# A change to a kernel

A Trainium2 kernel in Tile for eight cores. Each change is traced through the code before it is run; then its result is given, and at the end why.

## The inputs

From the reference program:

~~~python
D_MODEL = 1024
BATCH = 1
SEQ = 128
DEPTH = 1
DEC_BATCH = 1
DEC_SEQ = 256
PAST_LEN = 128
GRID_W = 64
D_CONV = D_MODEL
D_RNN = D_MODEL
N_RNN_HEADS = 8
RNN_HEAD_DIM = D_RNN // N_RNN_HEADS
CONV_MIX_W = 3
CONV_MIX_LEFT = 1
RNN_CONV_W = 4
RNN_CONV_LEFT = 2
RG_C = 8.0
N_GROUPS = 4
EXPERTS_PER_GROUP = 8
N_EXPERTS = N_GROUPS * EXPERTS_PER_GROUP
TOP_K = 2
D_EXPERT = 512
EPS = 1e-6
D_IN = 3 * D_CONV + 2 * D_RNN + 2 * D_MODEL
IN_SPLITS = (D_CONV, 2 * D_CONV, 3 * D_CONV, 3 * D_CONV + D_RNN, 3 * D_CONV + 2 * D_RNN,
             3 * D_CONV + 2 * D_RNN + D_MODEL)
F32 = jnp.float32
kernel_name = 'hybrid_conv_rglru_hmoe_diffusion_step'
~~~

The reference program's inputs, by name, type and shape, before any split over the cores:

~~~text
x_prompt: bfloat16 [1, 128, 1024]
x_sample: bfloat16 [1, 256, 1024]
state_rnn: bfloat16 [1, 1, 2, 1024]
c: bfloat16 [1, 1024]
c_ctx: bfloat16 [1024]
w_ada: bfloat16 [1, 1024, 6144]
b_ada: bfloat16 [1, 6144]
g_norm1: bfloat16 [1, 1024]
g_norm2: bfloat16 [1, 1024]
w_in: bfloat16 [1, 1024, 7168]
conv_w: bfloat16 [1, 3, 1024]
w_conv_out: bfloat16 [1, 1024, 1024]
rnn_conv_w: bfloat16 [1, 4, 1024]
rnn_conv_b: bfloat16 [1, 1024]
w_gate_a: bfloat16 [1, 2, 8, 128, 128]
b_gate_a: bfloat16 [1, 2, 1024]
w_gate_x: bfloat16 [1, 2, 8, 128, 128]
b_gate_x: bfloat16 [1, 2, 1024]
lam: bfloat16 [1, 2, 1024]
w_rnn_out: bfloat16 [1, 1024, 1024]
w_o: bfloat16 [1, 1024, 1024]
w_router_group: bfloat16 [1, 1024, 4]
b_router_group: bfloat16 [1, 4]
w_router_expert: bfloat16 [1, 1024, 32]
b_router_expert: bfloat16 [1, 32]
w1: bfloat16 [1, 32, 1024, 512]
w3: bfloat16 [1, 32, 1024, 512]
w2: bfloat16 [1, 32, 512, 1024]
g_final: bfloat16 [1024]
~~~

## The kernel

This version passes the check below. Parts that the changes do not touch are left out, as marked.

~~~python
import contextlib
import concourse.bass as bass
from concourse import mybir
F32 = mybir.dt.float32
BF = mybir.dt.bfloat16
F16 = mybir.dt.float16
I32 = mybir.dt.int32
ALU = mybir.AluOpType
ACT = mybir.ActivationFunctionType
AX = mybir.AxisListType
G = [list(range(8))]
EIGHT = ("core_a", "core_b", "hbm")
T = 384
CAP = 64
EPS = 1e-6
def input_shard_spec():
    last2 = (None, None, EIGHT)
    return {
        "c": (None, EIGHT),
        "c_ctx": (EIGHT,),
        "w_ada": (None, EIGHT, None),
        "conv_w": last2,
        "rnn_conv_w": last2,
        "rnn_conv_b": (None, EIGHT),
        "w_gate_a": (None, None, EIGHT, None, None),
        "w_gate_x": (None, None, EIGHT, None, None),
        "b_gate_a": last2,
        "b_gate_x": last2,
        "lam": last2,
        "state_rnn": (None, None, None, EIGHT),
        "w_conv_out": last2,
        "w_rnn_out": last2,
        "w_o": (None, EIGHT, None),
    }
def kernel(tc, ins, outs):
    nc = tc.nc
    V, P, PE, SP = nc.vector, nc.gpsimd, nc.tensor, nc.sync
    class InOrder:
        def __init__(self, eng):
            self.eng = eng
        def __getattr__(self, name):
            fn = getattr(self.eng, name)
            return lambda *a, **k: tc.keep_in_program_order(fn(*a, **k))
    S = InOrder(nc.scalar)
    with contextlib.ExitStack() as st:
        sb = st.enter_context(tc.sbuf_pool(name="sb", bufs=1))
        ps = st.enter_context(tc.psum_pool(name="ps", bufs=8))
        def tile(shape, dt, name):
            if name in OFF_E:
                return pe.tile(list(shape), dt, name=name, offset=OFF_E[name])
            if name in OFF_R:
                return pr.tile(list(shape), dt, name=name, offset=OFF_R[name])
            return sb.tile(list(shape), dt, name=name)
        pe = st.enter_context(tc.sbuf_pool(name="pe", bufs=1))
        pr = st.enter_context(tc.sbuf_pool(name="pr", bufs=1))
        OFF_E = {"x": 14336, "wadaB": 26624, "ZA": 34816, "H2": 34816,
# ... lines 57 to 61 left out
        OFF_R = {"thr": 0, "thi": 3072, "a": 6144, "a2": 9216, "u": 12288, "xp": 15360, "xc": 16160, "hf": 17696,
# ... lines 63 to 67 left out
        def dep(later, earlier, cls=mybir.DependencyClass.NoSync):
            tc.add_manual_dep(later.ins, earlier.ins.name,
                              mybir.DependencyInfo(cls, mybir.DependencyReason.DATA), reason="order")
        DEPTH = 4
        S.preload_act_table_set("natural_log_exp_and_others")
        prev = []
        def load(out, in_, small=False):
            d = SP.dma_start(out=out, in_=in_)
            if prev:
                dep(d, prev[-1])
            prev[:] = [d]
            if small:
                return d
            if len(last) >= DEPTH:
                dep(d, last[-DEPTH], mybir.DependencyClass.Sync)
            last.append(d)
            return d
        def bank(name):
            return ps.tile([128, 512], F32, name=name, tag="bank")
        pid = SP.partition_id()
        wz = sb.tile([128, 512], F16, name="wz")
        V.memset(wz[:], 0.0)
        def warm(n, mov=None, stat=None):
            p = bank("pw")
            m = wz[:, 0:128] if mov is None else mov
            s_ = wz[:, 0:128] if stat is None else stat
            for _ in range(n):
                PE.matmul(p[0:s_.shape[-1], 0:m.shape[-1]], s_, m, start=True, stop=True)
        warm(36)
        cT = tile([128, 2], BF, "cT")
        P.dma_start(out=cT[:, 0:1], in_=ins["c_ctx"][:].unsqueeze(1))
        P.dma_start(out=cT[:, 1:2], in_=ins["c"][0, :].unsqueeze(1))
        wada = tile([128, 2048], BF, "wada")
        load(wada[:, 0:1024], ins["w_ada"][0, :, 0:1024])
        load(wada[:, 1024:2048], ins["w_ada"][0, :, 1024:2048])
        x = tile([128, 3, 1024], BF, "x")
        load(x[:, 0, :], ins["x_prompt"][0])
        load(x[:, 1, :], ins["x_sample"][0, 0:128])
        load(x[:, 2, :], ins["x_sample"][0, 128:256])
        rows = tile([16, 128], BF, "rows")
        S.dma_start(out=rows[12:14, :], in_=ins["lam"][0])
        S.dma_start(out=rows[3:7, :], in_=ins["rnn_conv_w"][0])
        S.dma_start(out=rows[7:8, :], in_=ins["rnn_conv_b"][:, :])
        ident = tile([128, 128], F16, "ident")
        P.memset(ident[:], 1.0)
        P.affine_select(out=ident[:], in_=ident[:], compare_op=ALU.is_equal, fill=0.0, base=0,
                        pattern=[[-1, 128]], channel_multiplier=1)
        identb = tile([128, 128], BF, "identb")
# ... lines 116 to 119 left out
        P.memset(one1[:], 1.0)
        rowsA = tile([56, 128], BF, "rowsA")
        P.dma_start(out=rows[8:10, :], in_=ins["b_gate_a"][0])
        P.dma_start(out=rows[10:12, :], in_=ins["b_gate_x"][0])
        P.dma_start(out=rowsA[0:48, :], in_=ins["b_ada"][0, :].rearrange("(r j) -> r j", j=128))
        P.dma_start(out=rowsA[48:56, :], in_=ins["g_norm1"][0, :].rearrange("(r j) -> r j", j=128))
        P.dma_start(out=rows[0:3, :], in_=ins["conv_w"][0])
        P.dma_start(out=rows[14:16, :], in_=ins["state_rnn"][0, 0])
        def loadk(nm, key):
            a = tile([128, 8, 128], BF, nm)
            src = ins[key][0].rearrange("(k p) j -> p k j", p=128)
            for hh in range(2):
                load(a[:, 4 * hh:4 * hh + 4], src[:, 4 * hh:4 * hh + 4])
            return a
        win = {}
        wv = ins["w_in"][0]
# ... lines 136 to 142 left out
                wadaB = tile([128, 4096], BF, "wadaB")
# ... lines 144 to 164 left out
        w1, w3, w2 = [], [], []
        def load_expert(e, parts="132"):
            for nm, lst, kk in (("w1", w1, 8), ("w3", w3, 8), ("w2", w2, 4)):
                if nm[1] not in parts:
                    continue
                a = tile([128, kk, 4096 // kk], BF, f"{nm}_{e}")
                src = ins[nm][0, bass.ds(pid + 8 * e, 1)].rearrange("o (k p) j -> p (o k) j", p=128)
                for hh in range(4):
                    load(a[:, hh * kk // 4:(hh + 1) * kk // 4], src[:, hh * kk // 4:(hh + 1) * kk // 4])
                lst.append(a)
        load_expert(0)
        load_expert(1)
        ec = tile([128, 2], F32, "ec")
        S.activation(ec[:], cT[:], ACT.Exp, scale=-1.0)
        V.tensor_scalar_add(ec[:], ec[:], 1.0)
        V.reciprocal(ec[:], ec[:])
        sil = tile([128, 2], F32, "sil")
        V.tensor_mul(sil[:], ec[:], cT[:])
        s4 = tile([128, 4], F16, "s4")
        V.tensor_copy(s4[:, 0:2], sil[:])
        V.tensor_sub(s4[:, 2:4], sil[:], s4[:, 0:2])
        pa = bank("pa")
        for j in range(16):
            PE.matmul(pa[:, 4 * j:4 * j + 4], wada[:, 128 * j:128 * j + 128], s4[:], start=True, stop=True)
        m1s = tile([128, 32], F32, "m1s")
        V.tensor_reduce(m1s[:], pa[:, 0:64].rearrange("p (j h c) -> p j c h", h=2, c=2), AX.X, ALU.add)
        m1r = tile([128, 8, 32], F32, "m1r")
        with tc.collective(replica_groups=G, shared_outs=[m1r[:]], sems=1) as cc:
            n = cc.remote_dma_broadcast_einops(m1r[:], m1s[:], remote_sem=cc.sems[0], repeat="R p f -> S p R f")
            cc.wait_inc(cc.sems[0], n, acquire=[m1r[:]])
        rowsC = tile([16, 128], BF, "rowsC")
        P.dma_start(out=rowsC[0:8, :], in_=ins["g_norm2"][0, :].rearrange("(r j) -> r j", j=128))
        P.dma_start(out=rowsC[8:16, :], in_=ins["g_final"].rearrange("(r j) -> r j", j=128))
# ... lines 198 to 200 left out
        for t in range(3):
            junk = tile([128, 1024], F32, f"junk{t}")
            if t == 1:
                V.scalar_tensor_tensor(junk[:], x[:, t, :], 1.0, x[:, t, :], ALU.mult, ALU.mult, accum_out=ss[:, t:t + 1])
            else:
                S.activation(junk[:], x[:, t, :], ACT.Square, accum_out=ss[:, t:t + 1])
        S.activation(rstd[:], ss[:], ACT.Ln, bias=epsc[:, 0:1], scale=1.0 / 1024)
        S.activation(rstd[:], rstd[:], ACT.Exp, scale=-0.5)
        for t in range(3):
            V.tensor_scalar_mul(dhi[:, t, :], ident[:], rstd[:, t:t + 1])
        warm(12, wz[:, 0:256], s4[:])
        pb = bank("pb")
        PE.matmul(pb[:, 0:56], rowsA[:], identb[0:56, 0:56], start=True, stop=True)
        pA = tile([128, 72], F32, "pA")
        V.tensor_copy(pA[:, 0:56], pb[:, 0:56])
        pb2 = bank("pb2")
        PE.matmul(pb2[:, 0:16], rows[:], identb[0:16, 0:16], start=True, stop=True)
        par = tile([128, 16], F32, "par")
        V.tensor_copy(par[:], pb2[:, 0:16])
        hbias = tile([128, 4], F32, "hbias")
        V.tensor_scalar_mul(hbias[:], par[:, 8:12], 0.5)
        taps = tile([128, 7, 128], BF, "taps")
        for k in (3, 4, 5, 6, 0, 1, 2):
            P.tensor_scalar_mul(taps[:, k, :], identb[:], par[:, k:k + 1])
        lam = par[:, 12:14]
        la = tile([128, 2], F32, "la")
        S.activation(la[:], lam, ACT.Abs)
        ex = tile([128, 2], F32, "ex")
        S.activation(ex[:], la[:], ACT.Exp, scale=-1.0)
        up = tile([128, 2], F32, "up")
        V.tensor_scalar_add(up[:], ex[:], 1.0)
        lnu = tile([128, 2], F32, "lnu")
        S.activation(lnu[:], up[:], ACT.Ln)
        dd = tile([128, 2], F32, "dd")
        V.tensor_scalar(dd[:], up[:], -1.0, 1e-30, ALU.add, ALU.max)
        V.reciprocal(dd[:], dd[:])
        V.tensor_mul(lnu[:], lnu[:], ex[:])
        V.tensor_mul(lnu[:], lnu[:], dd[:])
        nsp = tile([128, 2], F32, "nsp")
        V.tensor_scalar(nsp[:], lam, -1.0, 0.0, ALU.mult, ALU.max)
        V.tensor_add(nsp[:], nsp[:], lnu[:])
        V.tensor_scalar_mul(nsp[:], nsp[:], -8.0)
        hnsp = tile([128, 2], F32, "hnsp")
        V.tensor_scalar_mul(hnsp[:], nsp[:], 0.5)
        S.preload_act_table_set("exp_and_others")
        xp = tile([128, 389], F16, "xp")
        P.memset(xp[:], 0.0)
        cvp = tile([128, 390], F16, "cvp")
        P.memset(cvp[:], 0.0)
        mod1 = tile([128, 16, 2], F32, "mod1")
        V.tensor_reduce(mod1[:].rearrange("p j c -> p (j c)"), m1r[:].rearrange("p r f -> p f r"), AX.X, ALU.add)
        V.tensor_add(mod1[:], mod1[:], pA[:, 0:16].unsqueeze(2).to_broadcast([128, 16, 2]))
        A1 = tile([128, 8, 2], F32, "A1")
        V.scalar_tensor_tensor(A1[:], mod1[:, 8:16, :], 1.0, pA[:, 48:56].unsqueeze(2).to_broadcast([128, 8, 2]),
                               ALU.add, ALU.mult)
        hT = [tile([128, T], F16, f"hT{k}") for k in range(8)]
        for k in range(8):
# ... lines 258 to 264 left out
            else:
                V.tensor_scalar(hT[k][:, 128:384], px[:, 128:384], A1[:, k, 1:2], mod1[:, k, 1:2], ALU.mult, ALU.add)
        def seg(s, p=None, k0=0, k1=8):
            if p is None:
                p = bank(f"u{s}")
            for k in range(k0, k1):
                PE.matmul(p[:, 0:T], win[s][:, k, :], hT[k][:], start=k == 0, stop=k == 7)
            return p
# ... lines 273 to 275 left out
        pc = seg(1, None, 0, 3)
        pxc = bank("pxc")
        for c0, s0, n_ in ((0, 0, 128), (128, 130, 256)):
            for k in range(4):
                PE.matmul(pxc[:, c0:c0 + n_], taps[:, 3 + k, :], xp[:, s0 + k:s0 + k + n_], start=k == 0, stop=k == 3)
        seg(1, pc, 3, 8)
        xc16 = tile([128, T], F16, "xc16")
        S.activation(xc16[:], pxc[:, 0:T], ACT.Identity, bias=par[:, 7:8])
        xc = tile([128, T], F32, "xc")
        V.tensor_scalar_add(xc[:], pxc[:, 0:T], par[:, 7:8])
        thr = tile([128, 2, T], F32, "thr")
        thi = tile([128, 2, T], F32, "thi")
# ... lines 288 to 291 left out
        hf = tile([128, T], F32, "hf")
        hb = tile([128, T], F32, "hb")
# ... lines 294 to 298 left out
        for d in range(2):
            S.activation(thr[:, d, :], pg["r", d][:, 0:T], ACT.Tanh, bias=hbias[:, d:d + 1], scale=0.5)
            S.activation(a[:, d, :], thr[:, d, :], ACT.Exp, bias=hnsp[:, d:d + 1], scale=hnsp[:, d:d + 1])
            S.activation(thi[:, d, :], pg["i", d][:, 0:T], ACT.Tanh, bias=hbias[:, 2 + d:3 + d], scale=0.5)
            V.tensor_mul(a2[:, d, :], a[:, d, :], a[:, d, :])
            V.tensor_scalar_min(a2[:, d, :], a2[:, d, :], 1.0)
            V.scalar_tensor_tensor(u[:, d, :], thi[:, d, :], 1.0, xc[:], ALU.add, ALU.mult)
        S.preload_act_table_set("sqrt_and_others")
        for d in range(2):
            S.activation(w[:, d, :], a2[:, d, :], ACT.Sqrt, bias=one1[:, 0:1], scale=-1.0)
        S.preload_act_table_set("exp_and_others")
        za = tile([128, T], F16, "za")
        cs = tile([128, T], F32, "cs")
        S.copy(cs[:], pc[:, 0:T])
        pv = seg(2)
        def grid(ap):
            return ap.rearrange("p (r c) -> p r c", r=4)
        V.tensor_mul(cvp[:, 1:129], pv[:, 0:128], cs[:, 0:128])
        V.tensor_mul(grid(cvp[:, 130:390])[:, :, 0:64], grid(pv[:, 128:384]), grid(cs[:, 128:384]))
        pbb = seg(0)
        bs = tile([128, T], F32, "bs")
        S.copy(bs[:], pbb[:, 0:T])
        pcv = bank("pcv")
        for k in range(3):
            PE.matmul(pcv[:, 0:128], taps[:, k, :], cvp[:, k:k + 128], start=k == 0, stop=k == 2)
        for k in range(3):
            PE.matmul(pcv[:, 128:384], taps[:, k, :], grid(cvp[:, 129:389])[:, :, k:k + 64] if k < 2 else
                      grid(cvp[:, 130:390])[:, :, 1:65], start=k == 0, stop=k == 2)
        V.tensor_mul(za[:], bs[:], pcv[:, 0:T])
        pa2 = bank("pa2")
        for j in range(32):
            PE.matmul(pa2[:, 4 * j:4 * j + 4], wadaB[:, 128 * j:128 * j + 128], s4[:], start=True, stop=True)
        m2s = tile([128, 64], F32, "m2s")
        V.tensor_reduce(m2s[:], pa2[:, 0:128].rearrange("p (j h c) -> p j c h", h=2, c=2), AX.X, ALU.add)
        m2r = tile([128, 8, 64], F32, "m2r")
        with tc.collective(replica_groups=G, shared_outs=[m2r[:]], sems=1) as cc:
            n = cc.remote_dma_broadcast_einops(m2r[:], m2s[:], remote_sem=cc.sems[0], repeat="R p f -> S p R f")
            cc.wait_inc(cc.sems[0], n, acquire=[m2r[:]])
        mod2 = tile([128, 4, 8, 2], F32, "mod2")
        V.tensor_reduce(mod2[:].rearrange("p s k c -> p (s k c)"), m2r[:].rearrange("p r f -> p f r"), AX.X, ALU.add)
        V.tensor_add(mod2[:], mod2[:], pA[:, 16:48].rearrange("p (s k) -> p s k", k=8).unsqueeze(3).to_broadcast([128, 4, 8, 2]))
        pbc = bank("pbc")
        PE.matmul(pbc[:, 0:16], rowsC[:], identb[0:16, 0:16], start=True, stop=True)
        V.tensor_copy(pA[:, 56:72], pbc[:, 0:16])
        A2 = tile([128, 8, 2], F32, "A2")
        V.scalar_tensor_tensor(A2[:], mod2[:, 2], 1.0, pA[:, 56:64].unsqueeze(2).to_broadcast([128, 8, 2]),
                               ALU.add, ALU.mult)
        V.tensor_scalar_mul(mod2[:, 0], mod2[:, 0], 0.5)
        def expand(src, name, dt=F32):
            o = tile([128, 8, 48], dt, name)
            P.tensor_copy(o[:, :, 0:16], src[:, :, 0:1].to_broadcast([128, 8, 16]))
            P.tensor_copy(o[:, :, 16:48], src[:, :, 1:2].to_broadcast([128, 8, 32]))
            return o
# ... lines 352 to 357 left out
        Bh = expand(B2hh[:], "Bh", F16)
        Bl = expand(B2l[:], "Bl", F16)
        g2e = expand(mod2[:, 3], "g2e")
        ZA = tile([128, 8, T], F16, "ZA")
        with tc.collective(replica_groups=G, shared_outs=[ZA[:]], sems=1) as cc:
            n = cc.remote_dma_broadcast_einops(ZA[:], za[:], remote_sem=cc.sems[0], repeat="R p f -> S p R f")
            cc.wait_inc(cc.sems[0], n, acquire=[ZA[:]])
        pgr = seg(4)
        g2 = tile([128, T], F32, "g2")
        ge = tile([128, T], F32, "ge")
        S.activation(g2[:], pgr[:, 0:T], ACT.Square)
        V.tensor_scalar(g2[:], g2[:], 0.044715, 1.0, ALU.mult, ALU.add)
        V.tensor_mul(g2[:], g2[:], pgr[:, 0:T])
        S.activation(g2[:], g2[:], ACT.Tanh, scale=0.7978845608028654)
        V.scalar_tensor_tensor(ge[:], g2[:], 1.0, pgr[:, 0:T], ALU.add, ALU.mult)
        for d in range(2):
            V.scalar_tensor_tensor(u[:, d, :], u[:, d, :], 0.5, w[:, d, :], ALU.mult, ALU.mult)
            if d == 0:
                V.tensor_tensor_scan(hf[:, 0:128], a[:, 0, 0:128], u[:, 0, 0:128], 0.0, ALU.mult, ALU.add)
                V.tensor_tensor_scan(hf[:, 128:384], a[:, 0, 128:384], u[:, 0, 128:384], par[:, 14:15], ALU.mult, ALU.add)
            else:
                V.tensor_tensor_scan(hb[:, 127::-1], a[:, 1, 127::-1], u[:, 1, 127::-1], 0.0, ALU.mult, ALU.add)
                V.tensor_tensor_scan(hb[:, 383:127:-1], a[:, 1, 383:127:-1], u[:, 1, 383:127:-1], par[:, 15:16],
                                     ALU.mult, ALU.add)
        zb = tile([128, 386], F16, "zb")
        S.copy(zb[:, 384:385], hf[:, 127:128])
        S.copy(zb[:, 385:386], hb[:, 0:1])
        hs = tile([128, T], F32, "hs")
        V.tensor_add(hs[:], hf[:], hb[:])
        V.scalar_tensor_tensor(zb[:, 0:T], hs[:], 0.5, ge[:], ALU.mult, ALU.mult)
        ZB = tile([128, 8, 386], F16, "ZB")
        with tc.collective(replica_groups=G, shared_outs=[ZB[:]], sems=1) as cc:
            n = cc.remote_dma_broadcast_einops(ZB[:], zb[:], remote_sem=cc.sems[0], repeat="R p f -> S p R f")
            cc.wait_inc(cc.sems[0], n, acquire=[ZB[:]])
        pma = seg(5)
        sa = tile([128, T], F32, "sa")
        S.activation(sa[:], pma[:, 0:T], ACT.Tanh, scale=0.5)
        pmb = seg(6)
        sbm = tile([128, T], F32, "sbm")
        S.activation(sbm[:], pmb[:, 0:T], ACT.Tanh, scale=0.5)
        S.preload_act_table_set("natural_log_exp_and_others")
        tri = tile([128, 128], BF, "tri")
        P.memset(tri[:], 1.0)
        P.affine_select(out=tri[:], in_=tri[:], compare_op=ALU.is_gt, fill=0.0, base=0,
                        pattern=[[1, 128]], channel_multiplier=-1)
        onesb = tile([128, 128], BF, "onesb")
        P.memset(onesb[:], 1.0)
        iota = tile([128, CAP], F16, "iota")
        P.iota(iota[:], pattern=[[1, CAP]], base=1, channel_multiplier=0, allow_small_or_imprecise_dtypes=True)
        pya = bank("pya")
        for R in range(8):
            PE.matmul(pya[:, 0:T], wco[:, R, :], ZA[:, R, :], start=R == 0, stop=R == 7)
        V.scalar_tensor_tensor(sa[:], sa[:], 1.0, pya[:, 0:T], ALU.add, ALU.mult)
        pyb = bank("pyb")
        for R in range(8):
            PE.matmul(pyb[:, 0:T], wro[:, R, :], ZB[:, R, 0:T], start=R == 0, stop=R == 7)
        V.scalar_tensor_tensor(sbm[:], sbm[:], 1.0, pyb[:, 0:T], ALU.add, ALU.mult)
        mx = tile([128, 8, 3, 16], F16, "mx")
        V.tensor_add(mx[:].rearrange("p s t i -> p t s i"), sa[:].rearrange("p (t s i) -> p t s i", t=3, s=8),
                     sbm[:].rearrange("p (t s i) -> p t s i", t=3, s=8))
        XS = tile([128, 8, 8, 48], F16, "XS")
        for k in range(8):
            pm = bank("pm")
            PE.matmul(pm[:, 0:T], wo[:, 128 * k:128 * k + 128], mx[:].rearrange("p s t i -> p (s t i)"), start=True, stop=True)
            src = pm[:, 0:T].rearrange("p (s t) -> p s t", s=8)
            if k % 2:
                S.copy(XS[:, :, k], src)
            else:
                V.tensor_copy(XS[:, :, k], src)
        XR = tile([128, 8, T], F16, "XR")
        with tc.collective(replica_groups=G, shared_outs=[XR[:]], sems=1) as cc:
            n = cc.remote_dma_broadcast_einops(XR[:], XS[:].rearrange("p s k t -> p s (k t)"),
                                               remote_sem=cc.sems[0], rearrange="R p S f -> S p R f")
            cc.wait_inc(cc.sems[0], n, acquire=[XR[:]])
        pxo = bank("pxo")
        for k in range(8):
# ... lines 434 to 442 left out
        wrv = wr[:, :, 4:36].rearrange("p k (g s) -> p k s g", s=8)
        def router(pt_, hi, lo, last):
            for c0, c1, get in ((0, 4, lambda k: wr[:, k, 0:4]), (4, 36, lambda k: wrv[:, k])):
                for k in range(8):
                    PE.matmul(pt_[0:48, c0:c1], hi[:, k, :], get(k), start=k == 0, stop=False)
                    PE.matmul(pt_[0:48, c0:c1], lo[:, k, :], get(k), start=False, stop=k == 7 and not last)
                if last:
                    bview = br[:, 0:4] if c0 == 0 else br[:, 4:36].rearrange("o (g s) -> o s g", s=8)
                    PE.matmul(pt_[0:48, c0:c1], onesb[0:1, 0:48], bview, start=False, stop=True)
        prb = bank("prb")
        router(prb, Bh, Bl, True)
        RB = tile([48, 36], F32, "RB")
        S.copy(RB[:], prb[0:48, 0:36])
        pst = bank("pst")
        for d in range(2):
            PE.matmul(pst[0:8, 128 * d:128 * d + 128], ZB[:, :, 384 + d], ident[:], start=True, stop=True)
        sto = tile([8, 2, 128], BF, "sto")
        S.copy(sto[:].rearrange("r d j -> r (d j)"), pst[0:8, 0:256])
        S.dma_start(out=outs[2][0, 0].rearrange("d (r j) -> r d j", j=128), in_=sto[:])
        warm(10, XS[:, 0].rearrange("p k t -> p (k t)"))
        pm = bank("pm")
        for R in range(8):
            PE.matmul(pm[:, 0:T], ident[:], XR[:, R, :], start=R == 0, stop=R == 7)
        load_expert(2, "13")
        load_expert(3, "13")
        for e in (2, 3):
            w2.append(tile([128, 4, 1024], BF, f"w2_{e}"))
        for n_ in range(2):
            for e in (2, 3):
                src = ins["w2"][0, bass.ds(pid + 8 * e, 1)].rearrange("o (k p) j -> p (o k) j", p=128)
                for hh in range(2):
                    load(w2[e][:, 2 * hh:2 * hh + 2, 512 * n_:512 * n_ + 512],
                         src[:, 2 * hh:2 * hh + 2, 512 * n_:512 * n_ + 512])
        def f(t):
            return t[:].rearrange("p k t -> p (k t)")
        x2 = tile([128, 8, 48], F32, "x2")
        V.tensor_mul(f(x2), pm[:, 0:384], f(g1e))
        V.tensor_add(f(x2), f(x2), f(xT))
        sq = tile([128, 8, 48], BF, "sq")
        S.activation(f(sq), f(x2), ACT.Square)
        h2 = tile([128, 8, 48], F32, "h2")
        V.tensor_mul(f(h2), f(x2), f(A2e))
        h2h = tile([128, 8, 48], F16, "h2h")
# ... lines 486 to 496 left out
        for hh in range(2):
            pt = bank("pt")
            for k in range(4):
                PE.matmul(pt[0:48, 128 * k:128 * k + 128], h2h[:, 4 * hh + k, :], ident[:], start=True, stop=True)
            pts.append(pt)
        prt = bank("prt")
        router(prt, h2h, h2l, False)
        warm(14, f(h2h))
        for hh in range(2):
            V.scalar_tensor_tensor(h2t[:, 512 * hh:512 * hh + 512], pts[hh][0:48, :], rs2[:, 0:1],
                                   B2t[:, 512 * hh:512 * hh + 512], ALU.mult, ALU.add)
        H2 = tile([128, 3, 1024], F16, "H2")
        L = tile([48, 36], F32, "L")
        V.scalar_tensor_tensor(L[:], prt[0:48, 0:36], rs2[:, 0:1], RB[:], ALU.mult, ALU.add)
        gmax = tile([48, 2], F32, "gmax")
        V.tensor_reduce(gmax[:, 0:1], L[:, 0:4], AX.X, ALU.max)
# ... lines 513 to 539 left out
        GT = tile([128, 3, 4], F32, "GT")
        with tc.collective(replica_groups=G, shared_outs=[H2[:], GT[:]], sems=2) as cc:
# ... lines 542 to 545 left out
            for t in range(3):
                n1 += cc.remote_dma_broadcast_einops(GT[:, t, :], gt[16 * t:16 * t + 16, :], remote_sem=cc.sems[1],
                                                     rearrange="R i (S g) -> S (R i) g")
            cc.wait_inc(cc.sems[1], n1, acquire=[GT[:]])
            cc.wait_inc(cc.sems[0], n0, acquire=[H2[:]])
        mk = tile([128, 3, 4], BF, "mk")
        V.tensor_scalar(mk[:], GT[:], 0.0, None, ALU.is_gt)
# ... lines 553 to 566 left out
        V.tensor_add(ctot[:], cum[:, 1], mk[:, 2])
        PE.matmul(pcnt[0:1, 0:4], onesb[:, 0:1], ctot[:], start=True, stop=True)
        cmax = tile([1, 1], F32, "cmax")
        V.tensor_reduce(cmax[:], pcnt[0:1, 0:4], AX.X, ALU.max)
        ci = tile([1, 1], I32, "ci")
        V.tensor_copy(ci[:], cmax[:])
        YS = tile([128, 2, 8, 4, 3, 16], F16, "YS")
        YX = tile([128, 8, 8, 48], F16, "YX")
        P.memset(YX[:].rearrange("p k s t -> p (k s t)"), 0.0)
        v16 = tile([128, 12], F16, "v16")
        oh = tile([128, 3, 4, CAP], F16, "oh")
        ohg = tile([128, 3, 4, CAP], F16, "ohg")
        hg = tile([128, 8, 4, CAP], F16, "hg")
        og = tile([128, 2, T], F16, "og")
        Y = tile([128, 2, 1024], F16, "Y")
        zts = [tile([128, 2, 4, CAP], BF, f"zt{q}") for q in range(2)]
        sls = [tile([128, 256], F32, f"sl{eo}") for eo in range(2)]
        def gather():
            V.tensor_copy(v16[:], vf)
            V.tensor_tensor(oh[:].rearrange("p t e s -> p (t e) s"),
# ... lines 587 to 590 left out
            for k in range(8):
# ... lines 592 to 597 left out
                else:
                    V.tensor_copy(hg[:, k].rearrange("p e s -> p (e s)"), pgt[:, 0:256])
        def scatter(q):
            pog = bank("pog")
            for t in range(3):
                PE.matmul(pog[:, 128 * t:128 * t + 128], ohg[:, t, 2 * q:2 * q + 2].rearrange("p e s -> p (e s)"),
                          ident[:], start=True, stop=True)
            V.tensor_copy(og[:, q, :], pog[:, 0:T])
        def hidden(e):
            q, eo = divmod(e, 2)
            ph = bank("ph")
            for wi, ww in ((0, w1[e]), (1, w3[e])):
                for ff in range(4):
                    for k in range(8):
                        PE.matmul(ph[:, 256 * wi + 64 * ff:256 * wi + 64 * ff + 64],
                                  ww[:, k, 128 * ff:128 * ff + 128], hg[:, k, e, :],
                                  start=k == 0, stop=k == 7)
            S.activation(sls[eo][:], ph[:, 0:256], ACT.Silu)
            V.tensor_mul(zts[q][:, eo].rearrange("p f s -> p (f s)"), sls[eo][:], ph[:, 256:512])
        def down(q, n_):
            py = bank("py")
            for ff in range(4):
                for eo in range(2):
                    PE.matmul(py[64 * eo:64 * eo + 64, :], zts[q][:, eo, ff, :],
                              w2[2 * q + eo][:, ff, 512 * n_:512 * n_ + 512], start=ff == 0, stop=ff == 3)
            V.tensor_copy(Y[:, q, 512 * n_:512 * n_ + 256], py[:, 0:256])
            S.copy(Y[:, q, 512 * n_ + 256:512 * n_ + 512], py[:, 256:512])
        def combine(k, extra=False):
            pc_ = bank("pc_")
            for q in range(2):
                PE.matmul(pc_[:, 0:T], Y[:, q, 128 * k:128 * k + 128], og[:, q, :], start=q == 0, stop=q == 1 and not extra)
            if extra:
                PE.matmul(pc_[:, 0:T], ident[:], YX[:, k].rearrange("p s t -> p (s t)"), start=False, stop=True)
            return pc_[:, 0:T]
# ... lines 632 to 663 left out
        YR = tile([128, 2, 8, 192], F16, "YR")
# ... lines 665 to 667 left out
        with tc.collective(replica_groups=G, shared_outs=[YR[:]], sems=2) as cc:
            for n_ in range(2):
                down(1, n_)
                for j in range(4):
                    k = 4 * n_ + j
                    src = combine(k, extra=bool(k % 2)).rearrange("p (t s i) -> p s t i", t=3, s=8)
                    if k % 2:
                        S.copy(YS[:, n_, :, j], src)
                    else:
                        V.tensor_add(YS[:, n_, :, j], src, YX[:, k].rearrange("p s t -> p (s t)").rearrange(
                            "p (t s i) -> p s t i", t=3, s=8))
                n = cc.remote_dma_broadcast_einops(YR[:, n_], YS[:, n_].rearrange("p s k t i -> p s (k t i)"),
                                                   remote_sem=cc.sems[n_], rearrange="R p S f -> S p R f")
                cc.wait_inc(cc.sems[n_], n, acquire=[YR[:, n_]])
                pyr = bank("pyr")
                for R in range(8):
                    PE.matmul(pyr[:, 0:192], ident[:], YR[:, n_, R, :], start=R == 0, stop=R == 7)
                h = slice(192 * n_, 192 * n_ + 192)
                ks = slice(4 * n_, 4 * n_ + 4)
                V.tensor_mul(f(x3)[:, h], pyr[:, 0:192], f(g2e)[:, h])
                V.tensor_add(f(x3)[:, h], f(x3)[:, h], f(x2)[:, h])
                S.activation(f(sq)[:, h], f(x3)[:, h], ACT.Square)
                for k in range(4 * n_, 4 * n_ + 4):
                    PE.matmul(pn[0:48, 0:1], sq[:, k, :], onesb[:, 0:1], start=k == 0, stop=k == 7)
                V.tensor_mul(o16[:, ks], x3[:, ks], pA[:, 64 + 4 * n_:68 + 4 * n_].unsqueeze(2).to_broadcast([128, 4, 48]))
# ... lines 693 to 695 left out
        ot = tile([48, 1024], BF, "ot")
        for hh in range(2):
# ... lines 698 to 700 left out
            if hh:
                S.activation(ot[:, 512:1024], po[0:48, :], ACT.Copy, scale=rs3[:, 0:1])
            else:
                V.tensor_scalar_mul(ot[:, 0:512], po[0:48, :], rs3[:, 0:1])
        O = tile([128, 3, 1024], BF, "O")
        with tc.collective(replica_groups=G, shared_outs=[O[:]], sems=1) as cc:
            n = 0
            for t in range(3):
                n += cc.remote_dma_broadcast_einops(O[:, t, :], ot[16 * t:16 * t + 16, :], remote_sem=cc.sems[0],
                                                    repeat="R i f -> S (R i) f")
            cc.wait_inc(cc.sems[0], n, acquire=[O[:]])
        SP.dma_start(out=outs[0][0], in_=O[:, 0, :])
        SP.dma_start(out=outs[1][0].rearrange("(t p) d -> p t d", p=128), in_=O[:, 1:3, :])
~~~

## The check

Each version is built for the chip and then run in the instruction-level simulator with its race detector on. The run must end, and the outputs must be finite and agree with the reference within bounds. A version can fail by a data race, a semaphore race, a deadlock, NaN or inf, wrong values, a read of memory that it has not written, or a refusal by the build. The simulator fills memory that was never written with NaN and refuses most reads of bytes that still belong to an earlier tile. Tile gives a tile its slot at its first write; tiles of one tag take their slots in the order in which the code first writes them, while other ready work may be reordered; a deadlock over slots is found when the kernel is built.

## Change 1, to the kernel above

~~~diff
--- before.py
+++ after.py
@@ -1,6 +1,7 @@
 import contextlib
 import concourse.bass as bass
 from concourse import mybir
+from concourse.libnrt import PhysicalAddress, get_dma_mask_from_physical, logical_to_physical_core_id
 F32 = mybir.dt.float32
 BF = mybir.dt.bfloat16
 F16 = mybir.dt.float16
@@ -11,6 +12,7 @@
 G = [list(range(8))]
 EIGHT = ("core_a", "core_b", "hbm")
 T = 384
+NARMS = 256
 CAP = 64
 EPS = 1e-6
 def input_shard_spec():
@@ -104,8 +106,9 @@
         load(x[:, 0, :], ins["x_prompt"][0])
         load(x[:, 1, :], ins["x_sample"][0, 0:128])
         load(x[:, 2, :], ins["x_sample"][0, 128:256])
-        rows = tile([16, 128], BF, "rows")
-        S.dma_start(out=rows[12:14, :], in_=ins["lam"][0])
+        rows = tile([14, 128], BF, "rows")
+        lamc = tile([128, 2], BF, "lamc")
+        S.dma_start(out=lamc[:], in_=ins["lam"][0].rearrange("d j -> j d"))
         S.dma_start(out=rows[3:7, :], in_=ins["rnn_conv_w"][0])
         S.dma_start(out=rows[7:8, :], in_=ins["rnn_conv_b"][:, :])
         ident = tile([128, 128], F16, "ident")
@@ -124,7 +127,7 @@
         P.dma_start(out=rowsA[0:48, :], in_=ins["b_ada"][0, :].rearrange("(r j) -> r j", j=128))
         P.dma_start(out=rowsA[48:56, :], in_=ins["g_norm1"][0, :].rearrange("(r j) -> r j", j=128))
         P.dma_start(out=rows[0:3, :], in_=ins["conv_w"][0])
-        P.dma_start(out=rows[14:16, :], in_=ins["state_rnn"][0, 0])
+        P.dma_start(out=rows[12:14, :], in_=ins["state_rnn"][0, 0])
         def loadk(nm, key):
             a = tile([128, 8, 128], BF, nm)
             src = ins[key][0].rearrange("(k p) j -> p k j", p=128)
@@ -176,6 +179,11 @@
         load_expert(1)
         ec = tile([128, 2], F32, "ec")
         S.activation(ec[:], cT[:], ACT.Exp, scale=-1.0)
+        lam = lamc[:]
+        la = tile([128, 2], F32, "la")
+        S.activation(la[:], lam, ACT.Abs)
+        ex = tile([128, 2], F32, "ex")
+        S.activation(ex[:], la[:], ACT.Exp, scale=-1.0)
         V.tensor_scalar_add(ec[:], ec[:], 1.0)
         V.reciprocal(ec[:], ec[:])
         sil = tile([128, 2], F32, "sil")
@@ -183,6 +191,10 @@
         s4 = tile([128, 4], F16, "s4")
         V.tensor_copy(s4[:, 0:2], sil[:])
         V.tensor_sub(s4[:, 2:4], sil[:], s4[:, 0:2])
+        up = tile([128, 2], F32, "up")
+        V.tensor_scalar_add(up[:], ex[:], 1.0)
+        lnu = tile([128, 2], F32, "lnu")
+        S.activation(lnu[:], up[:], ACT.Ln)
         pa = bank("pa")
         for j in range(16):
             PE.matmul(pa[:, 4 * j:4 * j + 4], wada[:, 128 * j:128 * j + 128], s4[:], start=True, stop=True)
@@ -208,29 +220,6 @@
         S.activation(rstd[:], rstd[:], ACT.Exp, scale=-0.5)
         for t in range(3):
             V.tensor_scalar_mul(dhi[:, t, :], ident[:], rstd[:, t:t + 1])
-        warm(12, wz[:, 0:256], s4[:])
-        pb = bank("pb")
-        PE.matmul(pb[:, 0:56], rowsA[:], identb[0:56, 0:56], start=True, stop=True)
-        pA = tile([128, 72], F32, "pA")
-        V.tensor_copy(pA[:, 0:56], pb[:, 0:56])
-        pb2 = bank("pb2")
-        PE.matmul(pb2[:, 0:16], rows[:], identb[0:16, 0:16], start=True, stop=True)
-        par = tile([128, 16], F32, "par")
-        V.tensor_copy(par[:], pb2[:, 0:16])
-        hbias = tile([128, 4], F32, "hbias")
-        V.tensor_scalar_mul(hbias[:], par[:, 8:12], 0.5)
-        taps = tile([128, 7, 128], BF, "taps")
-        for k in (3, 4, 5, 6, 0, 1, 2):
-            P.tensor_scalar_mul(taps[:, k, :], identb[:], par[:, k:k + 1])
-        lam = par[:, 12:14]
-        la = tile([128, 2], F32, "la")
-        S.activation(la[:], lam, ACT.Abs)
-        ex = tile([128, 2], F32, "ex")
-        S.activation(ex[:], la[:], ACT.Exp, scale=-1.0)
-        up = tile([128, 2], F32, "up")
-        V.tensor_scalar_add(up[:], ex[:], 1.0)
-        lnu = tile([128, 2], F32, "lnu")
-        S.activation(lnu[:], up[:], ACT.Ln)
         dd = tile([128, 2], F32, "dd")
         V.tensor_scalar(dd[:], up[:], -1.0, 1e-30, ALU.add, ALU.max)
         V.reciprocal(dd[:], dd[:])
@@ -243,6 +232,20 @@
         hnsp = tile([128, 2], F32, "hnsp")
         V.tensor_scalar_mul(hnsp[:], nsp[:], 0.5)
         S.preload_act_table_set("exp_and_others")
+        warm(8, None, s4[:])
+        pb = bank("pb")
+        PE.matmul(pb[:, 0:56], rowsA[:], identb[0:56, 0:56], start=True, stop=True)
+        pA = tile([128, 72], F32, "pA")
+        V.tensor_copy(pA[:, 0:56], pb[:, 0:56])
+        pb2 = bank("pb2")
+        PE.matmul(pb2[:, 0:14], rows[:], identb[0:14, 0:14], start=True, stop=True)
+        par = tile([128, 14], F32, "par")
+        V.tensor_copy(par[:], pb2[:, 0:14])
+        hbias = tile([128, 4], F32, "hbias")
+        V.tensor_scalar_mul(hbias[:], par[:, 8:12], 0.5)
+        taps = tile([128, 7, 128], BF, "taps")
+        for k in (3, 4, 5, 6, 0, 1, 2):
+            (V if k > 2 else P).tensor_scalar_mul(taps[:, k, :], identb[:], par[:, k:k + 1])
         xp = tile([128, 389], F16, "xp")
         P.memset(xp[:], 0.0)
         cvp = tile([128, 390], F16, "cvp")
@@ -281,6 +284,8 @@
         seg(1, pc, 3, 8)
         xc16 = tile([128, T], F16, "xc16")
         S.activation(xc16[:], pxc[:, 0:T], ACT.Identity, bias=par[:, 7:8])
+        cs = tile([128, T], F32, "cs")
+        S.copy(cs[:], pc[:, 0:T])
         xc = tile([128, T], F32, "xc")
         V.tensor_scalar_add(xc[:], pxc[:, 0:T], par[:, 7:8])
         thr = tile([128, 2, T], F32, "thr")
@@ -303,21 +308,24 @@
             V.tensor_mul(a2[:, d, :], a[:, d, :], a[:, d, :])
             V.tensor_scalar_min(a2[:, d, :], a2[:, d, :], 1.0)
             V.scalar_tensor_tensor(u[:, d, :], thi[:, d, :], 1.0, xc[:], ALU.add, ALU.mult)
+        pv = seg(2)
+        pbb = seg(0)
+        bs = tile([128, T], F32, "bs")
+        S.copy(bs[:], pbb[:, 0:T])
         S.preload_act_table_set("sqrt_and_others")
         for d in range(2):
             S.activation(w[:, d, :], a2[:, d, :], ACT.Sqrt, bias=one1[:, 0:1], scale=-1.0)
         S.preload_act_table_set("exp_and_others")
+        pa2 = bank("pa2")
+        for j in range(32):
+            PE.matmul(pa2[:, 4 * j:4 * j + 4], wadaB[:, 128 * j:128 * j + 128], s4[:], start=True, stop=True)
+        m2s = tile([128, 64], F32, "m2s")
+        V.tensor_reduce(m2s[:], pa2[:, 0:128].rearrange("p (j h c) -> p j c h", h=2, c=2), AX.X, ALU.add)
         za = tile([128, T], F16, "za")
-        cs = tile([128, T], F32, "cs")
-        S.copy(cs[:], pc[:, 0:T])
-        pv = seg(2)
         def grid(ap):
             return ap.rearrange("p (r c) -> p r c", r=4)
         V.tensor_mul(cvp[:, 1:129], pv[:, 0:128], cs[:, 0:128])
         V.tensor_mul(grid(cvp[:, 130:390])[:, :, 0:64], grid(pv[:, 128:384]), grid(cs[:, 128:384]))
-        pbb = seg(0)
-        bs = tile([128, T], F32, "bs")
-        S.copy(bs[:], pbb[:, 0:T])
         pcv = bank("pcv")
         for k in range(3):
             PE.matmul(pcv[:, 0:128], taps[:, k, :], cvp[:, k:k + 128], start=k == 0, stop=k == 2)
@@ -325,15 +333,48 @@
             PE.matmul(pcv[:, 128:384], taps[:, k, :], grid(cvp[:, 129:389])[:, :, k:k + 64] if k < 2 else
                       grid(cvp[:, 130:390])[:, :, 1:65], start=k == 0, stop=k == 2)
         V.tensor_mul(za[:], bs[:], pcv[:, 0:T])
-        pa2 = bank("pa2")
-        for j in range(32):
-            PE.matmul(pa2[:, 4 * j:4 * j + 4], wadaB[:, 128 * j:128 * j + 128], s4[:], start=True, stop=True)
-        m2s = tile([128, 64], F32, "m2s")
-        V.tensor_reduce(m2s[:], pa2[:, 0:128].rearrange("p (j h c) -> p j c h", h=2, c=2), AX.X, ALU.add)
         m2r = tile([128, 8, 64], F32, "m2r")
         with tc.collective(replica_groups=G, shared_outs=[m2r[:]], sems=1) as cc:
             n = cc.remote_dma_broadcast_einops(m2r[:], m2s[:], remote_sem=cc.sems[0], repeat="R p f -> S p R f")
             cc.wait_inc(cc.sems[0], n, acquire=[m2r[:]])
+        ZA = tile([128, 8, T], F16, "ZA")
+        with tc.collective(replica_groups=G, shared_outs=[ZA[:]], sems=1) as cc:
+            n = cc.remote_dma_broadcast_einops(ZA[:], za[:], remote_sem=cc.sems[0], repeat="R p f -> S p R f")
+            cc.wait_inc(cc.sems[0], n, acquire=[ZA[:]])
+        pgr = seg(4)
+        g2 = tile([128, T], F32, "g2")
+        ge = tile([128, T], F32, "ge")
+        S.activation(g2[:], pgr[:, 0:T], ACT.Square)
+        V.tensor_scalar(g2[:], g2[:], 0.044715, 1.0, ALU.mult, ALU.add)
+        V.tensor_mul(g2[:], g2[:], pgr[:, 0:T])
+        S.activation(g2[:], g2[:], ACT.Tanh, scale=0.7978845608028654)
+        V.scalar_tensor_tensor(ge[:], g2[:], 1.0, pgr[:, 0:T], ALU.add, ALU.mult)
+        for d in range(2):
+            V.scalar_tensor_tensor(u[:, d, :], u[:, d, :], 0.5, w[:, d, :], ALU.mult, ALU.mult)
+            if d == 0:
+                V.tensor_tensor_scan(hf[:, 0:128], a[:, 0, 0:128], u[:, 0, 0:128], 0.0, ALU.mult, ALU.add)
+                V.tensor_tensor_scan(hf[:, 128:384], a[:, 0, 128:384], u[:, 0, 128:384], par[:, 12:13], ALU.mult, ALU.add)
+            else:
+                V.tensor_tensor_scan(hb[:, 127::-1], a[:, 1, 127::-1], u[:, 1, 127::-1], 0.0, ALU.mult, ALU.add)
+                V.tensor_tensor_scan(hb[:, 383:127:-1], a[:, 1, 383:127:-1], u[:, 1, 383:127:-1], par[:, 13:14],
+                                     ALU.mult, ALU.add)
+        zb = tile([128, 386], F16, "zb")
+        S.copy(zb[:, 384:385], hf[:, 127:128])
+        S.copy(zb[:, 385:386], hb[:, 0:1])
+        hs = tile([128, T], F32, "hs")
+        V.tensor_add(hs[:], hf[:], hb[:])
+        V.scalar_tensor_tensor(zb[:, 0:T], hs[:], 0.5, ge[:], ALU.mult, ALU.mult)
+        ZB = tile([128, 8, 386], F16, "ZB")
+        with tc.collective(replica_groups=G, shared_outs=[ZB[:]], sems=1) as cc:
+            n = cc.remote_dma_broadcast_einops(ZB[:], zb[:], remote_sem=cc.sems[0], repeat="R p f -> S p R f")
+            cc.wait_inc(cc.sems[0], n, acquire=[ZB[:]])
+        pma = seg(5)
+        sa = tile([128, T], F32, "sa")
+        S.activation(sa[:], pma[:, 0:T], ACT.Tanh, scale=0.5)
+        pmb = seg(6)
+        sbm = tile([128, T], F32, "sbm")
+        S.activation(sbm[:], pmb[:, 0:T], ACT.Tanh, scale=0.5)
+        S.preload_act_table_set("natural_log_exp_and_others")
         mod2 = tile([128, 4, 8, 2], F32, "mod2")
         V.tensor_reduce(mod2[:].rearrange("p s k c -> p (s k c)"), m2r[:].rearrange("p r f -> p f r"), AX.X, ALU.add)
         V.tensor_add(mod2[:], mod2[:], pA[:, 16:48].rearrange("p (s k) -> p s k", k=8).unsqueeze(3).to_broadcast([128, 4, 8, 2]))
@@ -358,44 +399,8 @@
         Bh = expand(B2hh[:], "Bh", F16)
         Bl = expand(B2l[:], "Bl", F16)
         g2e = expand(mod2[:, 3], "g2e")
-        ZA = tile([128, 8, T], F16, "ZA")
-        with tc.collective(replica_groups=G, shared_outs=[ZA[:]], sems=1) as cc:
-            n = cc.remote_dma_broadcast_einops(ZA[:], za[:], remote_sem=cc.sems[0], repeat="R p f -> S p R f")
-            cc.wait_inc(cc.sems[0], n, acquire=[ZA[:]])
-        pgr = seg(4)
-        g2 = tile([128, T], F32, "g2")
-        ge = tile([128, T], F32, "ge")
-        S.activation(g2[:], pgr[:, 0:T], ACT.Square)
-        V.tensor_scalar(g2[:], g2[:], 0.044715, 1.0, ALU.mult, ALU.add)
-        V.tensor_mul(g2[:], g2[:], pgr[:, 0:T])
-        S.activation(g2[:], g2[:], ACT.Tanh, scale=0.7978845608028654)
-        V.scalar_tensor_tensor(ge[:], g2[:], 1.0, pgr[:, 0:T], ALU.add, ALU.mult)
-        for d in range(2):
-            V.scalar_tensor_tensor(u[:, d, :], u[:, d, :], 0.5, w[:, d, :], ALU.mult, ALU.mult)
-            if d == 0:
-                V.tensor_tensor_scan(hf[:, 0:128], a[:, 0, 0:128], u[:, 0, 0:128], 0.0, ALU.mult, ALU.add)
-                V.tensor_tensor_scan(hf[:, 128:384], a[:, 0, 128:384], u[:, 0, 128:384], par[:, 14:15], ALU.mult, ALU.add)
-            else:
-                V.tensor_tensor_scan(hb[:, 127::-1], a[:, 1, 127::-1], u[:, 1, 127::-1], 0.0, ALU.mult, ALU.add)
-                V.tensor_tensor_scan(hb[:, 383:127:-1], a[:, 1, 383:127:-1], u[:, 1, 383:127:-1], par[:, 15:16],
-                                     ALU.mult, ALU.add)
-        zb = tile([128, 386], F16, "zb")
-        S.copy(zb[:, 384:385], hf[:, 127:128])
-        S.copy(zb[:, 385:386], hb[:, 0:1])
-        hs = tile([128, T], F32, "hs")
-        V.tensor_add(hs[:], hf[:], hb[:])
-        V.scalar_tensor_tensor(zb[:, 0:T], hs[:], 0.5, ge[:], ALU.mult, ALU.mult)
-        ZB = tile([128, 8, 386], F16, "ZB")
-        with tc.collective(replica_groups=G, shared_outs=[ZB[:]], sems=1) as cc:
-            n = cc.remote_dma_broadcast_einops(ZB[:], zb[:], remote_sem=cc.sems[0], repeat="R p f -> S p R f")
-            cc.wait_inc(cc.sems[0], n, acquire=[ZB[:]])
-        pma = seg(5)
-        sa = tile([128, T], F32, "sa")
-        S.activation(sa[:], pma[:, 0:T], ACT.Tanh, scale=0.5)
-        pmb = seg(6)
-        sbm = tile([128, T], F32, "sbm")
-        S.activation(sbm[:], pmb[:, 0:T], ACT.Tanh, scale=0.5)
-        S.preload_act_table_set("natural_log_exp_and_others")
+        YX = tile([128, 8, 8, 48], F16, "YX")
+        P.memset(YX[:].rearrange("p k s t -> p (k s t)"), 0.0)
         tri = tile([128, 128], BF, "tri")
         P.memset(tri[:], 1.0)
         P.affine_select(out=tri[:], in_=tri[:], compare_op=ALU.is_gt, fill=0.0, base=0,
@@ -404,10 +409,13 @@
         P.memset(onesb[:], 1.0)
         iota = tile([128, CAP], F16, "iota")
         P.iota(iota[:], pattern=[[1, CAP]], base=1, channel_multiplier=0, allow_small_or_imprecise_dtypes=True)
+        wm = wz[:]
+        warm(6, wm, zb[:, 0:128])
         pya = bank("pya")
         for R in range(8):
             PE.matmul(pya[:, 0:T], wco[:, R, :], ZA[:, R, :], start=R == 0, stop=R == 7)
         V.scalar_tensor_tensor(sa[:], sa[:], 1.0, pya[:, 0:T], ALU.add, ALU.mult)
+        warm(4, wm, ZA[:, 0, 0:128])
         pyb = bank("pyb")
         for R in range(8):
             PE.matmul(pyb[:, 0:T], wro[:, R, :], ZB[:, R, 0:T], start=R == 0, stop=R == 7)
@@ -415,6 +423,7 @@
         mx = tile([128, 8, 3, 16], F16, "mx")
         V.tensor_add(mx[:].rearrange("p s t i -> p t s i"), sa[:].rearrange("p (t s i) -> p t s i", t=3, s=8),
                      sbm[:].rearrange("p (t s i) -> p t s i", t=3, s=8))
+        warm(5, wm, ZB[:, 0, 0:128])
         XS = tile([128, 8, 8, 48], F16, "XS")
         for k in range(8):
             pm = bank("pm")
@@ -458,8 +467,7 @@
             PE.matmul(pst[0:8, 128 * d:128 * d + 128], ZB[:, :, 384 + d], ident[:], start=True, stop=True)
         sto = tile([8, 2, 128], BF, "sto")
         S.copy(sto[:].rearrange("r d j -> r (d j)"), pst[0:8, 0:256])
-        S.dma_start(out=outs[2][0, 0].rearrange("d (r j) -> r d j", j=128), in_=sto[:])
-        warm(10, XS[:, 0].rearrange("p k t -> p (k t)"))
+        warm(10, wm, XS[:, 0, 7, 0:48])
         pm = bank("pm")
         for R in range(8):
             PE.matmul(pm[:, 0:T], ident[:], XR[:, R, :], start=R == 0, stop=R == 7)
@@ -475,6 +483,7 @@
                          src[:, 2 * hh:2 * hh + 2, 512 * n_:512 * n_ + 512])
         def f(t):
             return t[:].rearrange("p k t -> p (k t)")
+        warm(8, wm, XR[:, 0, 0:128])
         x2 = tile([128, 8, 48], F32, "x2")
         V.tensor_mul(f(x2), pm[:, 0:384], f(g1e))
         V.tensor_add(f(x2), f(x2), f(xT))
@@ -501,7 +510,7 @@
             pts.append(pt)
         prt = bank("prt")
         router(prt, h2h, h2l, False)
-        warm(14, f(h2h))
+        warm(12, wm, h2h[:, 0, :])
         for hh in range(2):
             V.scalar_tensor_tensor(h2t[:, 512 * hh:512 * hh + 512], pts[hh][0:48, :], rs2[:, 0:1],
                                    B2t[:, 512 * hh:512 * hh + 512], ALU.mult, ALU.add)
@@ -571,8 +580,6 @@
         ci = tile([1, 1], I32, "ci")
         V.tensor_copy(ci[:], cmax[:])
         YS = tile([128, 2, 8, 4, 3, 16], F16, "YS")
-        YX = tile([128, 8, 8, 48], F16, "YX")
-        P.memset(YX[:].rearrange("p k s t -> p (k s t)"), 0.0)
         v16 = tile([128, 12], F16, "v16")
         oh = tile([128, 3, 4, CAP], F16, "oh")
         ohg = tile([128, 3, 4, CAP], F16, "ohg")
@@ -676,12 +683,14 @@
                     else:
                         V.tensor_add(YS[:, n_, :, j], src, YX[:, k].rearrange("p s t -> p (s t)").rearrange(
                             "p (t s i) -> p s t i", t=3, s=8))
+                warm(9, wm, YS[:, n_, 0, 3].rearrange("p t i -> p (t i)"))
                 n = cc.remote_dma_broadcast_einops(YR[:, n_], YS[:, n_].rearrange("p s k t i -> p s (k t i)"),
                                                    remote_sem=cc.sems[n_], rearrange="R p S f -> S p R f")
                 cc.wait_inc(cc.sems[n_], n, acquire=[YR[:, n_]])
                 pyr = bank("pyr")
                 for R in range(8):
                     PE.matmul(pyr[:, 0:192], ident[:], YR[:, n_, R, :], start=R == 0, stop=R == 7)
+                warm(5, wm, YR[:, n_, 0, 0:128])
                 h = slice(192 * n_, 192 * n_ + 192)
                 ks = slice(4 * n_, 4 * n_ + 4)
                 V.tensor_mul(f(x3)[:, h], pyr[:, 0:192], f(g2e)[:, h])
@@ -704,10 +713,20 @@
                 V.tensor_scalar_mul(ot[:, 0:512], po[0:48, :], rs3[:, 0:1])
         O = tile([128, 3, 1024], BF, "O")
         with tc.collective(replica_groups=G, shared_outs=[O[:]], sems=1) as cc:
-            n = 0
-            for t in range(3):
-                n += cc.remote_dma_broadcast_einops(O[:, t, :], ot[16 * t:16 * t + 16, :], remote_sem=cc.sems[0],
-                                                    repeat="R i f -> S (R i) f")
-            cc.wait_inc(cc.sems[0], n, acquire=[O[:]])
+            for arm in tc.SwitchCoreId([mybir.EngineType.Pool], n=NARMS):
+                rank = arm.logical % 8
+                base = arm.logical % 128 - rank
+                def phys(r):
+                    return logical_to_physical_core_id(base + r, arm.node_id_4 & 1, trn_type="TRN2")
+                home = PhysicalAddress.from_phys(phys(0))
+                cc.remote_dma_fused([bass.RemoteDMATransfer(
+                    dma_engine_mask=get_dma_mask_from_physical(arm.pa.phys, phys(0)),
+                    pieces=[([ot[16 * t:16 * t + 16, :]],
+                             [bass.Dst(O[16 * rank:16 * rank + 16, t, :], rid=home.rid, pnc=home.pnc,
+                                       write_sem=cc.sems[0].sem)]) for t in range(3)])])
+                if rank == 0:
+                    n = sum(bin(get_dma_mask_from_physical(phys(r), phys(0))).count("1") for r in range(8))
+                    cc.wait_inc(cc.sems[0], n, acquire=[O[:]])
+        S.dma_start(out=outs[2][0, 0].rearrange("d (r j) -> r d j", j=128), in_=sto[:])
         SP.dma_start(out=outs[0][0], in_=O[:, 0, :])
         SP.dma_start(out=outs[1][0].rearrange("(t p) d -> p t d", p=128), in_=O[:, 1:3, :])
~~~

### Trace

1. Hunks, in order.
   - Imports of physical-address helpers; `NARMS = 256`.
   - `rows` shrinks to 14 rows. `lam` goes to a new tile `lamc` [128, 2] through a transposed DMA. `state_rnn` moves to rows 12:14.
   - `la`, `ex`, `up`, `lnu` move up beside `ec` and `s4`.
   - The block `pb`, `pA`, `pb2`, `par`, `hbias`, `taps` moves below `hnsp`. `par` becomes [128, 14], and the tap products split over V and P.
   - The `cs` copy moves before `xc`. `pv`, `pbb`, `bs` move before the Sqrt, and `pa2`, `m2s` before the `za` products.
   - The ZA and ZB broadcasts, with `pgr`, the scans, `pma` and `pmb`, move before `mod2`.
   - The `YX` memset moves up. `warm` calls gain new operands, with `wm = wz[:]`.
   - The `sto` store moves to the end.
   - The O broadcast becomes a gather to rank 0 inside `tc.SwitchCoreId`.

2. Do the row indices still match their readers? The DMAs write 0:3, 3:7, 7:8, 8:10, 10:12 and 12:14, which covers all 14 rows. The transpose matmul has K = 14, with `identb[0:14, 0:14]`, and fills columns 0:14 of `pb2`. Biases use 8:12, taps 0:7, and the conv bias 7:8. The scans now read `par[:, 12:13]` and `par[:, 13:14]`, which are the two state rows. No printed line still names column 14 or 15.

3. Is the `lamc` load right? For d = 0, 1 and j = 0..127, the view `"d j -> j d"` puts element (d, j) at partition j, column d. That is the layout `par[:, 12:14]` had. Its source's last dimension has step 128, which the Trainium skill's DMA page says lowers to one descriptor per element. That makes 256 short ones, far below 65,535 per engine. Source and destination are both BF, so there is no cast on the ACT queue.

4. Are the moved activations fed before they read? `la` reads `lamc`, `ex` reads `la`, `up` reads `ex`, `lnu` reads `up`. `dd`, `nsp` and `hnsp` stay later and read the same tiles. `lam` is now a BF operand of a V instruction with fp32 output, which converts on read. The active table set is `natural_log_exp_and_others`, holding Exp, Ln and Abs. The `exp_and_others` preload still follows `lnu` and the `rstd` pair. The order is sound.

5. Does S, kept in program order, wait on something that waits on it? `lnu` needs `up`, a V operation needing only `ex`, which S issues earlier. The later `cs` copy needs `pc`, completed by `seg(1, pc, 3, 8)` just above it. `bs` needs `pbb`, whose matmuls need `win[0]` and `hT`, neither of which waits for the Sqrt. No cycle appears in these links.

6. PSUM slots: eight banks of tag `bank`. First writes run `pc`, `pxc`, the four gate banks, `pv`, `pbb`, `pa2`, `pcv`. The first eight fill the slots. `pa2` needs one freed, and `pc` is freed by `S.copy(cs[:], pc[:, 0:T])`, earlier on S than `bs`. `pxc` is freed by `xc16` and `xc`, and the gate banks by the Tanh calls. None of these readers depends on `pa2` or `pcv`. `pv` stays live until the two `cvp` products, whose input `cs` exists by then. The allocation progresses.

7. Do the V products follow the right data? `cvp` is memset on P, then written by V from `pv` and `cs`. `pcv` reads `cvp` and the taps, and `za` reads `bs` and `pcv`. `taps` for k = 3..6 now come from V and k = 0..2 from P. Both read `identb` and `par` in SBUF, so P touches no PSUM.

8. ZA and ZB move ahead of `mod2`. Their sources `za` and `zb` are written before each broadcast. `zb` columns 384 and 385 come from `hf` and `hb`; 0:T comes from `hs` and `ge`. `mod2` reads `m2r`, acquired earlier by its own `wait_inc`. `pA[:, 16:48]` is written, and the `pbc` copy fills 56:72. Lines 352 to 357 are left out, so their operands cannot be followed.

9. Offsets: `cs`, `ZA` and `YX` now get their first write at another point. The visible map puts `wadaB` at 26624 through 34815 and `ZA` from 34816 through 40959, sharing only with the later `H2`. The rest of the map is left out, so whether `YX` (6144 bytes) shares an interval with a tile live between the old place and the new cannot be settled.

10. Warm operands. `zb[:, 0:128]`, `ZA[:, 0, 0:128]` and `ZB[:, 0, 0:128]` are F16 and stand after their writes or acquires. `XS[:, 0, 7, 0:48]` is written by the k = 7 S copy. `XR[:, 0, 0:128]` follows the XR wait. `h2h[:, 0, :]` is [128, 48], read by the matmuls above. `YS[:, n_, 0, 3]` is written at j = 3 by S. `YR[:, n_, 0, 0:128]` follows its acquire. The moving `wm` is 512 columns, giving one full bank of fp32. Each `pw` bank has no reader and is freed after its last matmul.

11. Final gather, first the indices. For rank 0 the destination is partitions 0:16; rank 3, 48:64; rank 7, 112:128. Each rank sends `ot[0:16]`, `ot[16:32]` and `ot[32:48]` to t = 0, 1, 2. That matches the old `"R i f -> S (R i) f"`, so rank 0 receives all 128 × 3 rows of 1024.

12. Does the count at rank 0 match? `n` sums the engines in each of the eight senders' masks toward `phys(0)`, the same helper that picks the sender's mask. Three pieces each name the same `write_sem`. If each piece incremented separately, the total would be 3n and a wait for n could pass early. The transfer is one fused object with one mask, and the count is one increment per engine. The Trainium skill says a DMA's last descriptor per engine posts the ordered increment, after that engine's data, which fits one increment per engine of a transfer. How the fused call spreads pieces is not printed.

13. On ranks 1 to 7, who writes `O`? No remote destination names those cores, and `wait_inc` is under `if rank == 0`. Yet `SP.dma_start(out=outs[0][0], in_=O[:, 0, :])` runs everywhere. So seven cores store whatever their `O` bytes hold, NaN or older data. On rank 0 the store follows the acquire. This matters if all eight copies of the output are compared, or if the simulator rejects the plain copy. Outputs were identical on all cores before; printed lines do not say which copy is read back. Sending only to a fixed home fits a read-back of rank 0 alone.

14. Moved `sto` store: the `sto` tile is written by S once, stored by S later, and has no later writer. `outs[2]` has one writer per core. The move closes there.

15. Weighing. The arithmetic, tables, banks and warm operands close. The riskiest new access is the store of `O` on ranks 1 to 7, a possible G or E. The home copy is closed by `cc.wait_inc(cc.sems[0], n, acquire=[O[:]])`. Second come the increment count of the fused pieces and the unseen offset of `YX`. The forecast is a narrow pass, with the unwritten `O` as the main risk.

Verdict before the run: it passes the check (chance of passing: 54 in 100).

### Result

The version read memory that it had not written, or went out of bounds.

~~~text
concourse.bass_interp.WorkerFailure: Worker process crashed during simulation: 2 (exit code 1), 3 (exit code 1), 4 (exit code 1), 5 (exit code 1), 7 (exit code 1)
Worker 2 raised RuntimeError: Attempt to read data for sbuf tensor O_2154 (id: 168) accessed memory that's potentially conflicting with
- YX_647 (line 54, id: 106)
(The other workers' errors are in this exception's `raised`, and on stderr.)
~~~

## Why change 1 failed

Another version passed the same check. Against the failing version:

~~~diff
--- before.py
+++ after.py
@@ -728,5 +728,6 @@
                     n = sum(bin(get_dma_mask_from_physical(phys(r), phys(0))).count("1") for r in range(8))
                     cc.wait_inc(cc.sems[0], n, acquire=[O[:]])
         S.dma_start(out=outs[2][0, 0].rearrange("d (r j) -> r d j", j=128), in_=sto[:])
-        SP.dma_start(out=outs[0][0], in_=O[:, 0, :])
-        SP.dma_start(out=outs[1][0].rearrange("(t p) d -> p t d", p=128), in_=O[:, 1:3, :])
+        with tc.If(pid == 0):
+            SP.dma_start(out=outs[0][0], in_=O[:, 0, :])
+            SP.dma_start(out=outs[1][0].rearrange("(t p) d -> p t d", p=128), in_=O[:, 1:3, :])
~~~

The new gather pushes `ot` only to `home`, which is `phys(0)`: `bass.Dst(O[16 * rank:16 * rank + 16, t, :], rid=home.rid, pnc=home.pnc` with `rank` picking the rows. So O is filled on core 0 alone, and `cc.wait_inc(cc.sems[0], n, acquire=[O[:]])` is declared only under `if rank == 0`. That call executes nothing; it makes core 0's later uses of O wait. On the others the join pads the count, so the stores are let through without any data. `SP.dma_start(out=outs[0][0], in_=O[:, 0, :])` and the store of `O[:, 1:3, :]` stand outside the arms and run on every core. Cores 1 to 7 therefore read an O that nothing wrote. Its bytes still belong to `YX`, and the message names that pair: O read, YX in conflict. Workers 2, 3, 4, 5 and 7 are listed, and the printed text does not say why 6 and 8 are not; only worker 2's error is shown, and the store that tripped is likely the first of the two.

The rule, a read of bytes still owned by an earlier tile, comes from the check's text and the message. The hunk's `with tc.If(pid == 0):` takes both stores away from the other cores, which cures the read. On a chip those cores would store old bytes to their outputs without error. Whether anyone uses those copies is not printed, so harm is unclear (not run).

The trace in hindsight. Step 13 reached the fault but did not settle it: "seven cores store whatever their `O` bytes hold" was followed by "Sending only to a fixed home fits a read-back of rank 0 alone." It weighed whether the outputs of the other cores are compared, and left open whether the simulator rejects the copy; step 15 kept this as the main risk and still forecast a pass. The check refuses the read itself, as its text says, whatever is done with the result, so the stores outside `if rank == 0` decided the case and step 15 should have forecast a failure by that read.

Step 9's remark that ZA shares "only with the later `H2`" holds for the visible entries of the map alone; the omitted part could hold other sharers.

Step 12 accepted one increment per engine as a fit, not a proof. The passing version keeps the same pieces and the same `n`, and its run met no fault there. It keeps the moved `YX` too, so neither doubt is a second fault in that run.

To carry over. When a broadcast to all cores becomes a gather to one, check every later read of the destination: each core that receives nothing and has not written those bytes itself through the destination tile must not execute it, even if its result goes unused.
